# A change to a kernel

A Trainium2 kernel in raw Bass. Each change is traced through the code before it is run; then its result is given, and at the end why.

## The inputs

From the reference program:

~~~python
D_MODEL = 1024
BATCH = 1
SEQ = 256
DEPTH = 2
POOL_WIDTH = D_MODEL // 4
POOL_WINDOWS = (2, 4, 8, 16)
POOL_GROUPS = len(POOL_WINDOWS)
POOL_GROUP_DIM = POOL_WIDTH // POOL_GROUPS
CONV_WIDTH = D_MODEL // 4
CONV_K = 3
HEAD_DIM = 64
ATTN_HEADS = 8
ATTN_WIDTH = ATTN_HEADS * HEAD_DIM
ROPE_DIM = HEAD_DIM // 4
ROPE_THETA = 500000.0
MOBA_BLOCK = 256
MOBA_TOPK = 3
Q_CHUNK = 32
N_BRANCH = 3
IN_WIDTH = POOL_WIDTH + 3 * CONV_WIDTH + 3 * ATTN_WIDTH + N_BRANCH * D_MODEL
D_FF = -(-8 * D_MODEL // (3 * 256)) * 256
EPS = 1e-6
NEG = -1e30
POS_OFFSET_MAX = 1024
CHUNK = 64
Q_BLOCK = 128
MLA_HEADS = 8
DIFF_HEADS = 4
FOX_HEADS = 4
D_MIX = (MLA_HEADS + DIFF_HEADS + FOX_HEADS) * HEAD_DIM
MLA_Q_RANK = 384
MLA_KV_RANK = 256
MLA_NOPE = 64
MLA_ROPE = 32
MLA_V = HEAD_DIM
DIFF_QK = HEAD_DIM // 2
DIFF_V = HEAD_DIM
DIFF_ROT = DIFF_QK // 4
DIFF_W = DIFF_HEADS * HEAD_DIM
FOX_W = FOX_HEADS * HEAD_DIM
N_EXPERTS = 16
N_GROUPS = 4
GROUP_SIZE = N_EXPERTS // N_GROUPS
def setup_inputs(seed=0):
    out = dict(first_inputs(seed))
    for name, value in second_inputs(seed + 1).items():
        if name != "x":
            out[name + "_2"] = value
    return out
def setup_inputs(seed=0):
    import zlib
    import numpy as np
    out = dict(_drawn_inputs(seed))
    spreads = {}
    factors = {'q_norm_w': 4.896,
     'k_norm_w': 3.933,
     'mla_q_norm_g_2': 8.0,
     'mla_kv_norm_g_2': 6.269,
     'diff_lam_q1_2': 3.51,
     'diff_lam_k1_2': 6.007,
     'diff_subln_g_2': 2.831}
    for name, (base, spread) in spreads.items():
        noise = np.random.default_rng([zlib.crc32(name.encode()), seed]).standard_normal(out[name].shape)
        drawn = base * np.exp(spread * noise) if base else spread * noise
        out[name] = jnp.asarray(drawn.astype(out[name].dtype))
    for name, factor in factors.items():
        out[name] = (out[name] * factor).astype(out[name].dtype)
    return out
~~~

## The kernel

This version passes the check below. Parts that the changes do not touch are left out, as marked.

~~~python
from contextlib import ExitStack
import numpy as np
import concourse.bass as bass
from concourse import mybir
F32 = mybir.dt.float32
F32R = mybir.dt.float32r
I32 = mybir.dt.int32
ALU = mybir.AluOpType
ACT = mybir.ActivationFunctionType
AX = mybir.AxisListType
P = 128
T = 256
D = 1024
KD = D // P
NT = T // P
LAYERS = 2
COLS = 512
UNITS = 4 * COLS
RAW = 3
SPLIT = 3
EPS = 1e-6
HEADS = 8
HD = 64
ROT = 16
# ... lines 25 to 53 left out
G_LAYER = len(RING1)
# ... lines 55 to 73 left out
MH, MQ, MN = 8, 96, 64
DH, DW, DROT = 4, 32, 8
FH, FW = 4, 66
NE, FE = 16, 512
ALPHA = (2 * LAYERS) ** 0.25
CAP = 64
# ... lines 80 to 84 left out
S2_OUT = S2_UKV + 2
S2_MOE = S2_OUT + 4
# ... lines 87 to 96 stand in the diff
J2_MOE = J2_OUT + 2
# ... lines 98 to 102 left out
AJ = MH + 2 * DH + FH
JOBS = [MH + i for i in range(2 * DH)] + list(range(MH)) + [MH + 2 * DH + i for i in range(FH)]
FIRST_DIFF, FIRST_MLA, FIRST_FOX = 0, 2 * DH, 2 * DH + MH
# ... lines 106 to 116 left out
    def __init__(self, sem, per, prime=0, per2=0):
        self.sem, self.per, self.prime, self.per2 = sem, per, prime, per2
    def at(self, l, k):
        return self.sem, l * self.per + (k + self.prime)
    def at2(self, l, k):
        return self.sem, l * self.per2 + (k + self.prime + LAYERS * self.per)
# ... lines 123 to 144 left out
def constants():
    ident = np.eye(P, dtype=np.float32)
# ... lines 147 to 162 left out
    return {"c_fold": fold, "c_ident": ident, "c_mask": mask, "c_mask2": mask2, "c_tri": tri, "c_count": count.reshape(P, 2 * T),
            "c_slot": rows(np.tile(np.arange(1, CAP + 1), 2).astype(np.float32)), "c_freq": rows(freq), "c_order": rows(order), "c_lam": rows(lam)}
def program(nc, A, out):
    with ExitStack() as top:
        def sb(name, shape, dt=F32, ctx=top):
            return ctx.enter_context(nc.sbuf_tensor(name, shape, dt))
        def sem(name):
            return top.enter_context(nc.semaphore(name))
        def counted(name, per, prime=0, per2=0):
            return Count(sem(name), per, prime, per2)
        gp = top.enter_context(nc.psum_tensor("gp", [P, 2, NT, COLS], F32))
        mp = top.enter_context(nc.psum_tensor("mp", [P, 4, COLS], F32))
# ... lines 175 to 183 left out
        xt_lo = sb("xt_lo", [P, KD, T], F32R, ctx=turned)
        turned.close()
# ... lines 186 to 193 stand in the diff
        NF = (ROT + KR + DROT) // 2
# ... lines 195 to 244 left out
        two = ExitStack()
# ... lines 246 to 251 left out
        h_lo = sb("h_lo", [P, NT, D], F32R, ctx=two)
# ... lines 253 to 257 left out
        subg = sb("subg", [P, LAYERS, HD], ctx=two)
# ... lines 259 to 265 stand in the diff
        lamt = sb("lamt", [P, 2, DW], ctx=two)
# ... lines 267 to 271 left out
        pr = sb("pr", [P, NT, IN2], ctx=two)
# ... lines 273 to 275 left out
# ... lines 276 to 282 stand in the diff
# ... lines 283 to 293 left out
        dg = sb("dg", [P, NT, NE], ctx=two)
        slots = sb("slots", [P, 2 * CAP], ctx=two)
        key = sb("key", [P, NT, NE], ctx=two)
# ... lines 297 to 306 left out
        sc2 = sb("sc2", [P, 3, 3 * P], ctx=heads)
        pt2 = sb("pt2", [P, 3 * P], ctx=heads)
# ... lines 309 to 332 stand in the diff
# ... lines 333 to 358 left out
# ... lines 359 to 371 stand in the diff
# ... lines 372 to 395 left out
# ... lines 396 to 408 stand in the diff
# ... lines 409 to 417 left out
        y_taken = counted("y_taken", 0, 0, 4)
        chosen = counted("chosen", 0, 0, 1)
        chosen_sum = counted("chosen_sum", 0, 0, 1)
# ... lines 421 to 439 stand in the diff
        v_chain = sem("v_chain")
# ... lines 441 to 478 left out
        def expert_weights(l, e, i):
            if i < 4:
                rows = A["exp_w_gate_2" if i % 2 == 0 else "exp_w_up_2"][l, e, 4 * P * (i // 2):4 * P * (i // 2 + 1), :]
# ... lines 482 to 487 left out
# ... lines 488 to 499 stand in the diff
            return S2_MOE + (EXP_UNITS - 6 + i if e == NE - 1 else 6 * e + 4 + i)
# ... lines 501 to 522 left out
        MOD_BANK = (0, 1, 0, 0, 0, 2)
        MOD_COL = (0, 0, 0, 0, KD, 0)
        bank_gu, bank_y, bank_tr, bank_xg = gp[:, 0, 0, :], gp[:, 0, 1, :], gp[:, 1, 0, :], gp[:, 1, 1, :]
# ... lines 526 to 533 stand in the diff
        def chunks_of_tile(bank):
            return bank.rearrange("p (k t) -> p k t", k=4)
# ... lines 536 to 539 left out
        def _(sp):
            sp.dma_start(ident[:, :], A["c_ident"]).then_inc(ident_in, 16)
            sp.dma_start(crows[:, :], A["c"][0].rearrange("(a p) -> a p", p=P)).then_inc(c_in, 16)
# ... lines 543 to 562 left out
            for l in range(LAYERS):
                for g, item in enumerate(RING1):
# ... lines 565 to 569 left out
                    if item[0] == "ada" and item[1] >= 6 * ADA:
                        sp.sem_inc(column_0, 1)
                        if l < LAYERS - 1:
                            load_group(item, l, g)
                        else:
                            sp.sem_inc(landed[g % RAW].sem, 16)
                    else:
                        load_group(item, l, g)
            for l in range(LAYERS):
# ... lines 579 to 587 stand in the diff
                for s in range(S2_MOE):
# ... lines 589 to 659 left out
        def _(act):
# ... lines 661 to 820 left out
            for l in range(LAYERS):
                def split(s, l=l):
                    _, units, cols = weights2(s, l)
                    part, there, _, before = ring2(s)
# ... lines 825 to 834 left out
                def take(q, dst):
                    act.wait_ge(*w_used.at2(l, job2_end(q) + 1))
                    act.activation(dst, gp[:, q % 2, 0, 0:dst.shape[-1]], ACT.Copy).then_inc(pair_free[q % 2].sem, 1)
# ... lines 838 to 841 left out
                def attend(i):
                    if turned_here(i):
                        act.wait_ge(*t2_done.at2(l, turn_of(i) + 1))
                        w = turn_width(i)
# ... lines 846 to 861 stand in the diff
# ... lines 862 to 919 left out
                for b in (1, 3):
                    act.wait_ge(*tr_done.at2(l, X2_H + b + 1))
                    act.activation(xf[:, 2 * b:2 * b + 2, :], chunks(mp[:, b, :]), ACT.Copy).then_inc(xf_act.sem, 1)
# ... lines 923 to 925 left out
                def last_use(e, i):
# ... lines 927 to 948 stand in the diff
# ... lines 949 to 951 left out
                def every_expert():
                    with act.Fori(0, NE) as e:
                        act.wait_ge(*gu_done.at2(l, e + 1))
# ... lines 955 to 961 stand in the diff
# ... lines 962 to 964 left out
                with act.Else():
# ... lines 966 to 972 stand in the diff
                    split(1, l + 1)
        @block.vector
        def _(dve):
            chain = [0]
            def link(ins, base=0):
                chain[0] += 1
# ... lines 979 to 985 stand in the diff
                dve.wait_ge(*landed[g % RAW].at(l, 16 * (g // RAW + 1)))
# ... lines 987 to 1434 left out
            for l in range(LAYERS):
# ... lines 1436 to 1458 left out
                def attend(i):
# ... lines 1460 to 1477 stand in the diff
                                dst = oa[:, t, HD * job:HD * (job + 1)]
                            elif job < MH + 2 * DH:
# ... lines 1480 to 1483 left out
# ... lines 1484 to 1490 stand in the diff
# ... lines 1491 to 1495 left out
                    dve.tensor_reduce(lame[:, :], lamt[:, :, :], AX.X, ALU.add).then_inc(lam_sum.sem, 1)
# ... lines 1497 to 1537 left out
# ... lines 1538 to 1544 stand in the diff
                    if stage == 2:
                        lk(dve.tensor_reduce(rt[:, 0:pairs].rearrange("p (t h) -> p t h", t=NT), od[:, :, :].rearrange("p t (h d) -> p t h d", d=HD), AX.X, ALU.add))
                        dve.tensor_scalar(rv[:, 0:pairs], rt[:, 0:pairs], 1.0 / HD, EPS, ALU.mult, ALU.add).then_inc(rv2_ready.sem, 1)
                    if stage == 3:
                        reciprocal_root(pairs, rs2_ready.at2(l, 2), lk)
                        lk(dve.tensor_tensor(d1h, d1h, rr[:, 0:pairs].rearrange("p (t h) -> p t h", t=NT).unsqueeze(3).broadcast_to((P, NT, DH, HD)), ALU.mult))
                        dve.tensor_tensor(d1h, d1h, subc[:, :].unsqueeze(1).unsqueeze(1).broadcast_to((P, NT, DH, HD)), ALU.mult).then_inc(oa_ready.sem, 1)
# ... lines 1552 to 1683 left out
                lk(dve.tensor_scalar(many[:, :], many[:, :], float(CAP), None, ALU.is_gt))
                dve.tensor_copy(dense_i[:, :], many[:, :]).then_inc(flag_ready.sem, 1)
# ... lines 1686 to 1724 stand in the diff
                        for j in range(2):
                            ins = dve.scalar_tensor_tensor(out=by_pairs(cen[:, t, :], j), in0=in_pairs(x[:, t, :], j), scalar=ALPHA,
                                                           in1=by_pairs(y, j), op0=ALU.mult, op1=ALU.add)
                            ins.then_inc(y_taken.sem, 1)
                    dve.wait_ge(*y_taken.at2(l, 4))
# ... lines 1730 to 1734 left out
                def every_expert():
# ... lines 1736 to 1744 left out
                    with dve.Fori(0, NE) as e:
# ... lines 1746 to 1754 left out
                        for n in range(2):
                            ys = cen[:, :, COLS * n:COLS * (n + 1)]
# ... lines 1757 to 1763 stand in the diff
# ... lines 1764 to 1773 left out
        def _(pe):
# ... lines 1775 to 1977 left out
            for l in range(LAYERS):
# ... lines 1979 to 2031 left out
                def scores(j):
                    w = job_width(JOBS[j])
# ... lines 2034 to 2058 stand in the diff
                    if turned_here(i):
# ... lines 2060 to 2064 left out
                for s in range(S2_UQ):
# ... lines 2066 to 2073 left out
                    if s == 8:
                        pe.wait_ge(*mla_ready.at2(l, 1))
                        for b in range(3):
                            turn(mp[:, b, :], pr, 2 * P * b, 2 if b < 2 else 1).then_inc(tr_done.sem, 1)
# ... lines 2078 to 2081 left out
                    attend(s - S2_UQ + 1)
# ... lines 2083 to 2089 stand in the diff
                attend(AJ + 2)
                pe.wait_ge(*ft_lo.at2(l, X2_O + 2))
                product(S2_OUT)
# ... lines 2093 to 2099 stand in the diff
                product(S2_OUT + 2, (0,)).then_inc(tile_done.sem, 1)
                product(S2_OUT + 3, (0,)).then_inc(tile_done.sem, 1)
# ... lines 2102 to 2129 left out
                for t in range(NT):
                    mm = pe.matmul(small[:, 2 * NE:3 * NE], ones[:, :], picked[:, t, :], start=t == 0, stop=t == 1)
                mm.then_inc(chosen_sum.sem, 1)
# ... lines 2133 to 2143 stand in the diff
                        part, there, read, before = ring2(unit_at(e, i + n))
                        pe.wait_ge(*there.at2(l, 16 * (before + 1)))
                        units.append((parts_of(part, 4, COLS), read))
                    for c in range(4):
                        for n, (w, read) in enumerate(units):
                            columns = slice(CAP * order[n], CAP * (order[n] + 1))
                            mm = pe.matmul(bank[columns, :], a[:, chunk0 + c, column0:column0 + CAP], w[:, c, :],
                                           start=first and c == 0, stop=last and c == 3)
# ... lines 2152 to 2158 stand in the diff
                        part, there, read, before = ring2(unit_at(e, i))
                        pe.wait_ge(*there.at2(l, 16 * (before + 1)))
                        w = parts_of(part, 2, D)
                        for c in range(2):
                            chunk = 2 * (i - 4) + c
                            for n in range(2):
                                mm = pe.matmul(bank_y[CAP * n:CAP * (n + 1), :], ag[:, CAP * chunk:CAP * (chunk + 1)], w[:, c, COLS * n:COLS * (n + 1)],
                                               start=chunk == 0, stop=chunk == 3)
# ... lines 2167 to 2207 stand in the diff
                        pe.wait_ge(*ax_ready.at2(l, e))
                        gate_up(e, 0)
# ... lines 2210 to 2215 stand in the diff
                        down(e - 1)
# ... lines 2217 to 2219 left out
                    scatter(NE - 1).then_inc(y_done.sem, 1)
                    for c in (gu_done, ab2_turned, down_done):
                        pe.sem_inc(c.sem, NE)
                def every_expert():
                    for e in range(NE):
                        pe.wait_ge(*y_added.at2(l, e + 1))
                        for i in range(6):
# ... lines 2227 to 2233 left out
                            part, there, read, before = ring2(unit_at(e, i))
# ... lines 2235 to 2248 left out
                            if i in (3, 5):
                                done = (gu_done, down_done)[i // 5]
                                mm.then_inc(done.sem, 1)
                                pe.wait_ge(*done.at2(l, e + 1))
# ... lines 2253 to 2259 stand in the diff
                dense = pe.value_load(dense_i[0:1, 0:1], min_val=0, max_val=1)
# ... lines 2261 to 2269 left out
def kernel(**inputs):
# ... lines 2271 to 2278 left out
    for name, a in arrays.items():
        A[name.removeprefix("in_")] = nc.dram_tensor(name, a.shape, mybir.dt.from_np(a.dtype), kind="ExternalInput").ap()
# ... lines 2281 to 2283 left out
~~~

## The check

Each version is built for the chip and then run in the instruction-level simulator with its race detector on. The run must end, and the outputs must be finite and agree with the reference within bounds. A version can fail by a data race, a semaphore race, a deadlock, NaN or inf, wrong values, a read of memory that it has not written, or a refusal by the build. The simulator fills memory that was never written with NaN and refuses most reads of bytes that still belong to an earlier tile.

## Change 1, to the kernel above

~~~diff
--- before.py
+++ after.py
@@ -87,10 +87,13 @@
 S2_LAYER = S2_MOE
 assert S2_MOE % SPLIT == 0 and SPLIT == RAW
 EXP_UNITS = 6 * NE
-DEEP = 4 * RAW
-TURNS = EXP_UNITS // DEEP
-assert EXP_UNITS % DEEP == 0
-GROUP = 8
+LATE = 2
+SLOTS = LATE + 4 * RAW
+def slot_uses(m):
+    return len(range(m, EXP_UNITS, SLOTS))
+GROUP = 4
+GROUPS = NE // GROUP
+PAIRS = KD // 2
 J2_UQ = IN2_JOBS
 J2_UKV = J2_UQ + 2
 J2_OUT = J2_UKV + 2
@@ -186,8 +189,12 @@
         xfs = ExitStack()
         xf = sb("xf", [P, KD, T], ctx=xfs)
         xfs.close()
-        xg_first = sb("xg_first", [P, KD, GROUP * CAP])
-        ft = sb("ft", [P, 2, 2 * T])
+        xg = sb("xg", [P, 2, KD, GROUP * CAP])
+        fts = ExitStack()
+        ft = sb("ft", [P, 2, 2 * T], ctx=fts)
+        fts.close()
+        yx_hi = sb("yx_hi", [P, COLS], F32R)
+        yx_lo = sb("yx_lo", [P, COLS], F32R)
         ident = sb("ident", [P, P])
         ones = sb("ones", [P, P])
         mask = sb("mask", [P, 3 * P])
@@ -259,7 +266,10 @@
         fbias = sb("fbias", [P, LAYERS, FH], ctx=two)
         rw = sb("rw", [P, KD, 32], ctx=two)
         fold = sb("fold", [P, NE], ctx=two)
-        lparts = sb("lparts", [P, T], ctx=two)
+        routed = ExitStack()
+        lparts = sb("lparts", [P, T], ctx=routed)
+        routed.close()
+        back = sb("back", [P, T], F32R, ctx=two)
         rbias = sb("rbias", [P, NE], ctx=two)
         cgc = sb("cgc", [P, CQ + CKV], ctx=two)
         subc = sb("subc", [P, HD], ctx=two)
@@ -276,7 +286,7 @@
         rt1 = sb("rt1", [P, NT * MH * KR], ctx=latent)
         rt2 = sb("rt2", [P, NT * MH * KR], ctx=latent)
         latent.close()
-        xg_second = sb("xg_second", [P, KD, GROUP * CAP], ctx=two)
+        raw_late = sb("raw_late", [P, LATE, UNITS], ctx=two)
         nmax2 = sb("nmax2", [P, 3, NT], ctx=two)
         rsum2 = sb("rsum2", [P, 3, NT], ctx=two)
         rinv2 = sb("rinv2", [P, 3, NT], ctx=two)
@@ -309,24 +319,25 @@
         heads.close()
         raw_more = sb("raw_more", [P, RAW, UNITS], ctx=two)
         h_hi = sb("h_hi", [P, NT, D], F32R, ctx=two)
-        pick = sb("pick", [P, NT, GROUP * CAP], F32R, ctx=two)
+        pick = sb("pick", [P, 2, NT, GROUP * CAP], F32R, ctx=two)
         two.close()
         sg2, ab2 = pr[:, :, 0:COLS], pr[:, :, COLS:2 * COLS]
-        ag, yx = pr[:, 0, COLS:COLS + 4 * CAP], pr[:, 0, D:D + COLS]
+        ag = pr[:, 0, COLS:COLS + 4 * CAP]
         gx, ax = pr[0:CAP, 1, 0:COLS], pr[0:CAP, 1, COLS:D]
-        place = pr[:, :, D + COLS:D + COLS + 2 * CAP]
-        xg = (xg_first, xg_second)
-        back = cgc[:, 0:T]
+        gate_rows = pr[:, 0, D:D + 2 * GROUP * CAP].rearrange("p (b n) -> p b n", b=2)
+        gated = pr[:, 1, D:D + NT * GROUP * CAP].rearrange("p (t n) -> p t n", t=NT)
         oa = cen
         merged = u[:, :, 3 * COLS:5 * COLS]
         o = u[:, :, 0:COLS]
         stationary = {"xt": (xt_hi, xt_lo), "bt": (bt_hi, bt_lo), "at": (at_hi, at_lo)}
-        landed = [counted(f"landed{i}", 16 * G_LAYER // RAW, 0, 16 * (S2_MOE // RAW + TURNS)) for i in range(RAW)]
-        raw_read = [counted(f"raw_read{i}", G_LAYER // RAW, 1, S2_MOE // RAW + TURNS) for i in range(RAW)]
-        landed_more = [counted(f"landed_more{i}", 0, 0, 16 * TURNS) for i in range(RAW)]
-        more_read = [counted(f"more_read{i}", 0, 1, TURNS) for i in range(RAW)]
-        landed_deep = [counted(f"landed_deep{i}", 0, 0, 16 * TURNS) for i in range(2 * RAW)]
-        deep_read = [counted(f"deep_read{i}", 0, 1, TURNS) for i in range(2 * RAW)]
+        landed = [counted(f"landed{i}", 16 * G_LAYER // RAW, 0, 16 * (S2_MOE // RAW + slot_uses(LATE + i))) for i in range(RAW)]
+        raw_read = [counted(f"raw_read{i}", G_LAYER // RAW, 1, S2_MOE // RAW + slot_uses(LATE + i)) for i in range(RAW)]
+        landed_late = [counted(f"landed_late{i}", 0, 0, 16 * slot_uses(i)) for i in range(LATE)]
+        late_read = [counted(f"late_read{i}", 0, 1, slot_uses(i)) for i in range(LATE)]
+        landed_more = [counted(f"landed_more{i}", 0, 0, 16 * slot_uses(LATE + RAW + i)) for i in range(RAW)]
+        more_read = [counted(f"more_read{i}", 0, 1, slot_uses(LATE + RAW + i)) for i in range(RAW)]
+        landed_deep = [counted(f"landed_deep{i}", 0, 0, 16 * slot_uses(LATE + 2 * RAW + i)) for i in range(2 * RAW)]
+        deep_read = [counted(f"deep_read{i}", 0, 1, slot_uses(LATE + 2 * RAW + i)) for i in range(2 * RAW)]
         hi_done = counted("hi_done", S_LAYER, 0, S2_LAYER)
         w_used = counted("w_used", S_LAYER, SPLIT, S2_LAYER)
         pair_free = [counted(f"pair_free{p}", 2 * PAIR_USES[p], 2, 2 * PAIR2_USES[p]) for p in range(2)]
@@ -359,13 +370,13 @@
         pct_done = counted("pct_done", 1)
         pct_taken = counted("pct_taken", 3)
         pads_zero = counted("pads_zero", 2)
-        s_done = counted("s_done", HEADS)
-        s_max = counted("s_max", HEADS)
-        e_done = counted("e_done", 2 * HEADS)
-        pt_done = counted("pt_done", HEADS)
-        pt_taken = counted("pt_taken", HEADS)
-        o_done = counted("o_done", HEADS)
-        o_taken = counted("o_taken", HEADS)
+        s_done = counted("s_done", HEADS, 0, AJ)
+        s_max = counted("s_max", HEADS, 0, AJ)
+        e_done = counted("e_done", 2 * HEADS, 0, 2 * AJ)
+        pt_done = counted("pt_done", HEADS, 0, AJ)
+        pt_taken = counted("pt_taken", HEADS, 0, AJ)
+        o_done = counted("o_done", HEADS, 0, AJ)
+        o_taken = counted("o_taken", HEADS, 0, AJ)
         pooled = counted("pooled", 1)
         gates_ready = counted("gates_ready", 6)
         merged_ready = counted("merged_ready", 2)
@@ -396,13 +407,6 @@
         km_ready = counted("km_ready", 0, 0, 1)
         t2_done = counted("t2_done", 0, 0, TURNED)
         t2_taken = counted("t2_taken", 0, 0, TURNED)
-        s2_done = counted("s2_done", 0, 0, AJ)
-        s2_max = counted("s2_max", 0, 0, AJ)
-        e2_done = counted("e2_done", 0, 0, 2 * AJ)
-        p2_done = counted("p2_done", 0, 0, AJ)
-        p2_taken = counted("p2_taken", 0, 0, AJ)
-        o2_done = counted("o2_done", 0, 0, AJ)
-        o2_taken = counted("o2_taken", 0, 0, AJ)
         oa_ready = counted("oa_ready", 0, 0, 1)
         logits_done = counted("logits_done", 0, 0, 1)
         rsc_ready = counted("rsc_ready", 0, 0, 1)
@@ -421,19 +425,22 @@
         flag_ready = counted("flag_ready", 0, 0, 1)
         flag_seen = sem("flag_seen")
         loads = sem("loads")
-        pick_ready = counted("pick_ready", 0, 0, NT * NE // GROUP)
-        gathered = counted("gathered", 0, 0, 2 * KD)
-        xg_dve = counted("xg_dve", 0, 0, KD // 2 + KD)
-        xg_act = counted("xg_act", 0, 0, KD // 2)
+        pick_ready = counted("pick_ready", 0, 0, NT * GROUPS)
+        gathered = counted("gathered", 0, 0, PAIRS * GROUPS)
+        xg_dve = counted("xg_dve", 0, 0, PAIRS // 2 + PAIRS * (GROUPS - 1))
+        xg_act = counted("xg_act", 0, 0, PAIRS // 2)
+        gated_ready = counted("gated_ready", 0, 0, GROUPS)
+        gates_summed = counted("gates_summed", 0, 0, GROUPS)
+        gate_rows_ready = counted("gate_rows_ready", 0, 0, GROUPS)
         hh_ready = counted("hh_ready", 0, 0, 2)
         hl_ready = counted("hl_ready", 0, 0, 2)
         silux = counted("silux", 0, 0, NE)
         ax_ready = counted("ax_ready", 0, 0, NE)
-        place_ready = counted("place_ready", 0, 0, NE)
         ax_turned = counted("ax_turned", 0, 0, NE)
-        back_ready = counted("back_ready", 0, 0, NE)
+        back_ready = counted("back_ready", 0, 0, 2 * NE)
         ag_ready = counted("ag_ready", 0, 0, NE)
-        yx_ready = counted("yx_ready", 0, 0, NE)
+        yx_hi_ready = counted("yx_hi_ready", 0, 0, NE)
+        yx_lo_ready = counted("yx_lo_ready", 0, 0, NE)
         y_done = counted("y_done", 0, 0, 1)
         out_done = sem("out_done")
         rows_free = sem("rows_free")
@@ -488,12 +495,17 @@
         def ring2(n):
             if n < S2_MOE:
                 return raw[:, n % RAW], landed[n % RAW], raw_read[n % RAW], n // RAW
-            turns, m = divmod(n - S2_MOE, DEEP)
+            turns, m = divmod(n - S2_MOE, SLOTS)
+            if m < LATE:
+                return raw_late[:, m], landed_late[m], late_read[m], turns
+            m -= LATE
             if m < RAW:
                 return raw[:, m], landed[m], raw_read[m], S2_MOE // RAW + turns
             if m < 2 * RAW:
                 return raw_more[:, m - RAW], landed_more[m - RAW], more_read[m - RAW], turns
             return raw_deep[:, m - 2 * RAW], landed_deep[m - 2 * RAW], deep_read[m - 2 * RAW], turns
+        def tokens_of(group, c):
+            return xg[:, group % 2, 2 * c:2 * c + 2, :].rearrange("p k n -> p (k n)")
         def unit_at(e, i):
             if i < 4:
                 return S2_MOE + (i if e == 0 else 6 * e - 2 + i)
@@ -526,8 +538,8 @@
         small = bank_tr
         turned_banks = [mp[:, b, :] for b in range(4)]
         out_banks = [gp[:, 0, 0, :], gp[:, 0, 1, :], mp[:, 2, :], mp[:, 3, :]]
-        first_banks = (bank_xg, bank_tr, bank_y, bank_gu, bank_xg, bank_tr, bank_y, bank_xg)
-        assert NE == 2 * GROUP and KD == GROUP and GROUP * CAP == COLS
+        first_banks = (bank_gu, bank_y, bank_tr, bank_xg)
+        assert PAIRS == GROUP and 2 * GROUP * CAP == COLS
         abt = sg2
         def chunks(bank):
             return bank.rearrange("p (k t) -> p k t", k=2)
@@ -579,9 +591,12 @@
                 def load(n, src):
                     part, there, read, before = ring2(n)
                     units, cols = src.shape[1:]
-                    if n == S2_MOE + RAW:
+                    if n == S2_MOE:
+                        sp.wait_ge(*km_ready.at2(l, 1))
+                        sp.wait_ge(*w_used.at2(l, S2_OUT))
+                    if n == S2_MOE + LATE + RAW:
                         sp.wait_ge(*oa_ready.at2(l, 1))
-                    if n == S2_MOE + 2 * RAW:
+                    if n == S2_MOE + LATE + 2 * RAW:
                         sp.wait_ge(*w_used.at2(l, S2_MOE))
                     sp.wait_ge(*read.at2(l, before))
                     sp.dma_start(parts_of(part, units, cols), src).then_inc(there.sem, 16)
@@ -846,16 +861,16 @@
                         act.activation(qkt[0:w, turn_of(i) % 2, :], mp[0:w, 0, :], ACT.Copy).then_inc(t2_taken.sem, 1)
                     j = i - 2
                     if 0 <= j < AJ:
-                        act.wait_ge(*s2_max.at2(l, j + 1))
+                        act.wait_ge(*s_max.at2(l, j + 1))
                         if j >= 3:
-                            act.wait_ge(*o2_taken.at2(l, j - 2))
+                            act.wait_ge(*o_taken.at2(l, j - 2))
                         for t, (a, b) in enumerate(((0, P), (P, 3 * P))):
                             act.activation(sc2[:, j % 3, a:b], sc2[:, j % 3, a:b], ACT.Exp, bias=nmax2[:, j % 3, t:t + 1],
-                                           accum_out=rsum2[:, j % 3, t:t + 1]).then_inc(e2_done.sem, 1)
+                                           accum_out=rsum2[:, j % 3, t:t + 1]).then_inc(e_done.sem, 1)
                     j = i - 3
                     if 0 <= j < AJ:
-                        act.wait_ge(*p2_done.at2(l, j + 1))
-                        act.activation(pt2[:, :], mp[:, 2, 0:3 * P], ACT.Copy).then_inc(p2_taken.sem, 1)
+                        act.wait_ge(*pt_done.at2(l, j + 1))
+                        act.activation(pt2[:, :], mp[:, 2, 0:3 * P], ACT.Copy).then_inc(pt_taken.sem, 1)
                 high_x(X2_IN)
                 for s in range(S2_UQ):
                     split(s + 2)
@@ -927,22 +942,28 @@
                     _, _, read, before = ring2(unit_at(e, i))
                     return read.at2(l, before + 1)
                 def take_turned(e):
-                    act.wait_ge(*ax_turned.at2(l, e + 1))
-                    act.activation(back, bank_tr[:, T:2 * T], ACT.Copy).then_inc(back_ready.sem, 1)
-                    act.activation(ag, bank_tr[:, 0:T], ACT.Copy).then_inc(ag_ready.sem, 1)
+                    act.wait_ge(*ag_ready.at2(l, e + 1))
+                    for half in range(2):
+                        act.activation(back[CAP * half:CAP * (half + 1), :], bank_tr[0:CAP, T:2 * T], ACT.Copy).then_inc(back_ready.sem, 1)
+                def take_gates(group):
+                    act.wait_ge(*gates_summed.at2(l, group + 1))
+                    act.activation(gate_rows[:, group % 2, :], bank_xg[:, 0:GROUP * CAP], ACT.Copy).then_inc(gate_rows_ready.sem, 1)
                 def silu_x(e):
                     act.wait_ge(*last_use(e, 3))
                     act.activation(gx, bank_gu[CAP:2 * CAP, :], ACT.Silu).then_inc(silux.sem, 1)
                 def result(e):
                     act.wait_ge(*last_use(e, 5))
-                    act.activation(yx, bank_y, ACT.Copy).then_inc(yx_ready.sem, 1)
+                    act.activation(yx_hi[:, :], bank_y, ACT.Copy).then_inc(yx_hi_ready.sem, 1)
                 def gathered_experts():
-                    for c in range(1, KD, 2):
+                    for c in range(1, PAIRS, 2):
                         act.wait_ge(*gathered.at2(l, c + 1))
-                        act.activation(xg[0][:, c, :], first_banks[c], ACT.Copy).then_inc(xg_act.sem, 1)
+                        act.activation(tokens_of(0, c), first_banks[c], ACT.Copy).then_inc(xg_act.sem, 1)
+                    take_gates(0)
                     silu_x(0)
                     for e in range(1, NE):
                         take_turned(e - 1)
+                        if e % GROUP == 2 and e // GROUP + 1 < GROUPS:
+                            take_gates(e // GROUP + 1)
                         silu_x(e)
                         result(e - 1)
                     take_turned(NE - 1)
@@ -955,7 +976,7 @@
                         act.activation(sg2, gp[:, 0, :, :], ACT.Silu).then_inc(silu2_done.sem, 1)
                         act.wait_ge(*ab2_turned.at2(l, e + 1))
                         act.activation(abt, mp[:, 0:2, :], ACT.Copy).then_inc(abt_taken.sem, 1)
-                    for c, n in ((silux, NE), (back_ready, NE), (ag_ready, NE), (yx_ready, NE), (xg_act, KD // 2)):
+                    for c, n in ((silux, NE), (back_ready, 2 * NE), (yx_hi_ready, NE), (xg_act, PAIRS // 2), (gate_rows_ready, GROUPS)):
                         act.sem_inc(c.sem, n)
                 act.wait_ge(*flag_ready.at2(l, 1))
                 act.sem_inc(loads, 1)
@@ -966,7 +987,7 @@
                     every_expert()
                 if l < LAYERS - 1:
                     for slot_read in deep_read:
-                        act.wait_ge(*slot_read.at2(l, TURNS))
+                        act.wait_ge(*slot_read.at2(l, slot_read.per2))
                     split(0, l + 1)
                 layer_norm_root(rv2_ready.at2(l, 5))
                 if l < LAYERS - 1:
@@ -979,7 +1000,7 @@
                 assert chain[0] < CHAIN
                 ins.then_inc(v_chain, 1)
                 dve.wait_ge(v_chain, base + chain[0])
-            for slot_read in more_read + deep_read:
+            for slot_read in late_read + more_read + deep_read:
                 dve.sem_inc(slot_read.sem, slot_read.prime)
             def ada(n, g, l, lk):
                 vec, i = divmod(n, ADA)
@@ -1460,18 +1481,18 @@
                     j = i - 1
                     if 0 <= j < AJ:
                         scale, m = job_operands(JOBS[j])[3:]
-                        dve.wait_ge(*s2_done.at2(l, j + 1))
+                        dve.wait_ge(*s_done.at2(l, j + 1))
                         if j >= 3:
-                            dve.wait_ge(*p2_done.at2(l, j - 2))
+                            dve.wait_ge(*pt_done.at2(l, j - 2))
                         lk(dve.scalar_tensor_tensor(out=sc2[:, j % 3, :], in0=mp[:, 1, 0:3 * P], scalar=scale,
                                                     in1=m[:, :], op0=ALU.mult, op1=ALU.add))
                         dve.tensor_reduce(nmax2[:, j % 3, 0:1], sc2[:, j % 3, 0:P], AX.X, ALU.max, negate=True)
-                        dve.tensor_reduce(nmax2[:, j % 3, 1:2], sc2[:, j % 3, P:3 * P], AX.X, ALU.max, negate=True).then_inc(s2_max.sem, 1)
+                        dve.tensor_reduce(nmax2[:, j % 3, 1:2], sc2[:, j % 3, P:3 * P], AX.X, ALU.max, negate=True).then_inc(s_max.sem, 1)
                     j = i - 4
                     if 0 <= j < AJ:
-                        dve.wait_ge(*e2_done.at2(l, 2 * j + 2))
+                        dve.wait_ge(*e_done.at2(l, 2 * j + 2))
                         lk(dve.reciprocal(rinv2[:, j % 3, :], rsum2[:, j % 3, :]))
-                        dve.wait_ge(*o2_done.at2(l, j + 1))
+                        dve.wait_ge(*o_done.at2(l, j + 1))
                         job = JOBS[j]
                         for t in range(NT):
                             if job < MH:
@@ -1484,7 +1505,7 @@
                             ins = dve.tensor_scalar(dst, mp[:, 3, HD * t:HD * (t + 1)], rinv2[:, j % 3, t:t + 1], None, ALU.mult)
                             if t == 0:
                                 lk(ins)
-                        ins.then_inc(o2_taken.sem, 1)
+                        ins.then_inc(o_taken.sem, 1)
                 def small_parameters():
                     dve.wait_ge(params2_in, PARAMS2)
                     lk(dve.tensor_copy(cgc[:, :], cg[:, l:l + 1, :].rearrange("p a n -> p (a n)")))
@@ -1538,7 +1559,7 @@
                 pairs = NT * DH
                 def difference(stage):
                     if stage == 0:
-                        dve.wait_ge(*o2_taken.at2(l, FIRST_MLA))
+                        dve.wait_ge(*o_taken.at2(l, FIRST_MLA))
                         lk(dve.scalar_tensor_tensor(out=d1, in0=od[:, :, :], scalar=nlam[:, :], in1=d1, op0=ALU.mult, op1=ALU.add))
                     if stage == 1:
                         lk(dve.tensor_tensor(od[:, :, :], d1, d1, ALU.mult))
@@ -1686,39 +1707,66 @@
                 lk(dve.tensor_tensor(key[:, :, :], small[:, 0:NT * NE].rearrange("p (t n) -> p t n", t=NT),
                                      rank[:, :, :].rearrange("p (t g) i -> p t (g i)", t=NT), ALU.mult))
                 def select(group):
-                    if group:
-                        dve.wait_ge(*gathered.at2(l, KD * group))
+                    if group >= 2:
+                        dve.wait_ge(*ax_turned.at2(l, GROUP * (group - 1)))
                     shape = (P, GROUP, CAP)
                     for t in range(NT):
-                        dve.tensor_tensor(pick[:, t, :].rearrange("p (r n) -> p r n", r=GROUP),
+                        dve.tensor_tensor(pick[:, group % 2, t, :].rearrange("p (r n) -> p r n", r=GROUP),
                                           slots[:, 0:CAP].unsqueeze(1).broadcast_to(shape),
                                           key[:, t, GROUP * group:GROUP * (group + 1)].unsqueeze(2).broadcast_to(shape),
                                           ALU.is_equal).then_inc(pick_ready.sem, 1)
+                def gate_slots(group):
+                    if group:
+                        dve.wait_ge(*gates_summed.at2(l, group))
+                    dve.wait_ge(*pick_ready.at2(l, NT * (group + 1)))
+                    shape = (P, GROUP, CAP)
+                    for t in range(NT):
+                        ins = dve.tensor_tensor(gated[:, t, :].rearrange("p (r n) -> p r n", r=GROUP),
+                                                pick[:, group % 2, t, :].bitcast(F32).rearrange("p (r n) -> p r n", r=GROUP),
+                                                dg[:, t, GROUP * group:GROUP * (group + 1)].unsqueeze(2).broadcast_to(shape), ALU.mult)
+                    ins.then_inc(gated_ready.sem, 1)
                 select(0)
-                def select_gates(e):
-                    if e:
-                        dve.wait_ge(*ax_turned.at2(l, e))
-                    for t in range(NT):
-                        ins = dve.tensor_scalar(place[:, t, :], slots[:, :], key[:, t, e:e + 1], dg[:, t, e:e + 1],
-                                                ALU.is_equal, ALU.mult)
-                    ins.then_inc(place_ready.sem, 1)
                 def take_tokens(group, c, bank):
-                    dve.wait_ge(*gathered.at2(l, KD * group + c + 1))
-                    dve.tensor_copy(xg[group][:, c, :], bank).then_inc(xg_dve.sem, 1)
+                    dve.wait_ge(*gathered.at2(l, PAIRS * group + c + 1))
+                    dve.tensor_copy(tokens_of(group, c), bank).then_inc(xg_dve.sem, 1)
                 def gate_up(e):
                     _, _, read, before = ring2(unit_at(e, 3))
                     dve.wait_ge(*read.at2(l, before + 1))
                     dve.wait_ge(*silux.at2(l, e + 1))
                     dve.tensor_tensor(ax, gx, bank_gu[0:CAP, :], ALU.mult).then_inc(ax_ready.sem, 1)
+                def gate_turned(e):
+                    dve.wait_ge(*ax_turned.at2(l, e + 1))
+                    dve.wait_ge(*gate_rows_ready.at2(l, e // GROUP + 1))
+                    r = CAP * (e % GROUP)
+                    gate = gate_rows[:, (e // GROUP) % 2, r:r + CAP].unsqueeze(1).broadcast_to((P, 4, CAP))
+                    dve.tensor_tensor(ag.rearrange("p (c n) -> p c n", c=4), bank_tr[:, 0:T].rearrange("p (c n) -> p c n", c=4),
+                                      gate, ALU.mult).then_inc(ag_ready.sem, 1)
+                def low_result(e):
+                    dve.wait_ge(*yx_hi_ready.at2(l, e + 1))
+                    dve.tensor_tensor(yx_lo[:, :], bank_y, yx_hi[:, :].bitcast(F32), ALU.subtract).then_inc(yx_lo_ready.sem, 1)
                 def gathered_experts():
-                    for c in range(0, KD, 2):
+                    for c in range(0, PAIRS, 2):
                         take_tokens(0, c, first_banks[c])
+                    gate_slots(0)
                     select(1)
-                    for e in range(NE):
-                        select_gates(e)
+                    gate_up(0)
+                    take_tokens(1, 0, bank_xg)
+                    for e in range(1, NE):
+                        if e >= 2:
+                            low_result(e - 2)
+                        gate_turned(e - 1)
+                        following = e // GROUP + 1
+                        if following < GROUPS:
+                            if e % GROUP == 0:
+                                select(following)
+                            if e % GROUP == 1:
+                                gate_slots(following)
                         gate_up(e)
-                        if e < KD:
-                            take_tokens(1, e, bank_xg)
+                        if following < GROUPS:
+                            take_tokens(following, e % GROUP, bank_xg)
+                    low_result(NE - 2)
+                    gate_turned(NE - 1)
+                    low_result(NE - 1)
                     dve.wait_ge(*y_done.at2(l, 1))
                     for t in range(NT):
                         y = mp[:, 2 * t:2 * t + 2, :].rearrange("p a n -> p (a n)")
@@ -1757,7 +1805,8 @@
                             dve.tensor_tensor(ys, ys, gp[:, n, :, :], ALU.add).then_inc(y_halves.sem, 1)
                         dve.wait_ge(*y_halves.at2(l, e * 2 + 2))
                         dve.sem_inc(y_added.sem, 1)
-                    for c, n in ((pick_ready, NT * (NE // GROUP - 1)), (xg_dve, KD // 2 + KD), (ax_ready, NE), (place_ready, NE), (y_taken, 4)):
+                    for c, n in ((pick_ready, NT * (GROUPS - 1)), (xg_dve, PAIRS // 2 + PAIRS * (GROUPS - 1)), (gated_ready, GROUPS),
+                                 (ax_ready, NE), (ag_ready, NE), (yx_lo_ready, NE), (y_taken, 4)):
                         dve.sem_inc(c.sem, n)
                 dve.wait_ge(*flag_ready.at2(l, 1))
                 dve.sem_inc(loads, 1)
@@ -2034,25 +2083,25 @@
                     r = DW * ((j - FIRST_DIFF) % TOGETHER) if FIRST_DIFF <= j < FIRST_MLA else 0
                     pe.wait_ge(*t2_taken.at2(l, turn_of(j) + 1))
                     if j:
-                        pe.wait_ge(*s2_max.at2(l, j))
+                        pe.wait_ge(*s_max.at2(l, j))
                     qk = qkt[r:r + w, turn_of(j) % 2, :]
                     pe.matmul(mp[:, 1, 0:P], qk[:, 0:P], qk[:, T:T + P], start=True, stop=True)
-                    pe.matmul(mp[:, 1, P:3 * P], qk[:, P:T], qk[:, T:2 * T], start=True, stop=True).then_inc(s2_done.sem, 1)
+                    pe.matmul(mp[:, 1, P:3 * P], qk[:, P:T], qk[:, T:2 * T], start=True, stop=True).then_inc(s_done.sem, 1)
                 def turn_p(j):
-                    pe.wait_ge(*e2_done.at2(l, 2 * j + 2))
+                    pe.wait_ge(*e_done.at2(l, 2 * j + 2))
                     if j:
-                        pe.wait_ge(*p2_taken.at2(l, j))
+                        pe.wait_ge(*pt_taken.at2(l, j))
                     for a in range(3):
                         mm = pe.transpose(mp[:, 2, P * a:P * (a + 1)], sc2[:, j % 3, P * a:P * (a + 1)], ident[:, :])
-                    mm.then_inc(p2_done.sem, 1)
+                    mm.then_inc(pt_done.sem, 1)
                 def weigh(j):
-                    pe.wait_ge(*p2_taken.at2(l, j + 1))
+                    pe.wait_ge(*pt_taken.at2(l, j + 1))
                     if j:
-                        pe.wait_ge(*o2_taken.at2(l, j))
+                        pe.wait_ge(*o_taken.at2(l, j))
                     v = job_operands(JOBS[j])[2]
                     pe.matmul(mp[:, 3, 0:HD], pt2[:, 0:P], v[:, 0, :], start=True, stop=True)
                     pe.matmul(mp[:, 3, HD:2 * HD], pt2[:, P:2 * P], v[:, 0, :], start=True, stop=False)
-                    pe.matmul(mp[:, 3, HD:2 * HD], pt2[:, 2 * P:3 * P], v[:, 1, :], start=False, stop=True).then_inc(o2_done.sem, 1)
+                    pe.matmul(mp[:, 3, HD:2 * HD], pt2[:, 2 * P:3 * P], v[:, 1, :], start=False, stop=True).then_inc(o_done.sem, 1)
                 def attend(i):
                     if 0 <= i - 1 < AJ:
                         scores(i - 1)
@@ -2083,7 +2132,7 @@
                 for i in range(BETWEEN, AJ + 1):
                     attend(i)
                 pe.wait_ge(*pair_free[0].at2(l, 10))
-                pe.wait_ge(*o2_taken.at2(l, FIRST_FOX))
+                pe.wait_ge(*o_taken.at2(l, FIRST_FOX))
                 for b in range(2):
                     turn(out_banks[b], oa, 2 * P * b).then_inc(tr_done.sem, 1)
                 attend(AJ + 1)
@@ -2093,7 +2142,7 @@
                 attend(AJ + 3)
                 product(S2_OUT + 1)
                 pe.wait_ge(*oa_ready.at2(l, 1))
-                pe.wait_ge(*o2_taken.at2(l, AJ))
+                pe.wait_ge(*o_taken.at2(l, AJ))
                 for b in range(2, 4):
                     turn(out_banks[b], oa, 2 * P * b).then_inc(tr_done.sem, 1)
                 pe.wait_ge(*ft_lo.at2(l, X2_O + 4))
@@ -2133,11 +2182,21 @@
                 def gather(group, c, bank):
                     if c == 0:
                         pe.wait_ge(*pick_ready.at2(l, NT * (group + 1)))
+                    for k in range(2):
+                        for t in range(NT):
+                            for h in (h_hi, h_lo):
+                                mm = pe.matmul(bank[:, GROUP * CAP * k:GROUP * CAP * (k + 1)], h[:, t, P * (2 * c + k):P * (2 * c + k + 1)],
+                                               pick[:, group % 2, t, :], start=t == 0 and h is h_hi, stop=t == 1 and h is h_lo)
+                    mm.then_inc(gathered.sem, 1)
+                def sum_gates(group):
+                    pe.wait_ge(*gated_ready.at2(l, group + 1))
+                    if group == 0:
+                        pe.wait_ge(*xg_act.at2(l, PAIRS // 2))
+                    else:
+                        pe.wait_ge(*xg_dve.at2(l, PAIRS // 2 + PAIRS * (group - 1) + 2))
                     for t in range(NT):
-                        for h in (h_hi, h_lo):
-                            mm = pe.matmul(bank, h[:, t, P * c:P * (c + 1)], pick[:, t, :],
-                                           start=t == 0 and h is h_hi, stop=t == 1 and h is h_lo)
-                    mm.then_inc(gathered.sem, 1)
+                        mm = pe.matmul(bank_xg[:, 0:GROUP * CAP], ones[:, :], gated[:, t, :], start=t == 0, stop=t == NT - 1)
+                    mm.then_inc(gates_summed.sem, 1)
                 def side_by_side(e, i, a, chunk0, column0, order, bank, first, last):
                     units = []
                     for n in range(2):
@@ -2152,7 +2211,7 @@
                             if c == 3:
                                 mm.then_inc(read.sem, 1)
                 def gate_up(e, half):
-                    side_by_side(e, 2 * half, xg[e // GROUP], 4 * half, CAP * (e % GROUP), (1, 0), bank_gu, half == 0, half == 1)
+                    side_by_side(e, 2 * half, xg[:, (e // GROUP) % 2], 4 * half, CAP * (e % GROUP), (1, 0), bank_gu, half == 0, half == 1)
                 def down(e):
                     pe.wait_ge(*ag_ready.at2(l, e + 1))
                     for i in range(4, 6):
@@ -2167,41 +2226,47 @@
                         mm.then_inc(read.sem, 1)
                 def turn_gathered(e):
                     pe.wait_ge(*ax_ready.at2(l, e + 1))
-                    pe.wait_ge(*place_ready.at2(l, e + 1))
+                    r = CAP * (e % GROUP)
                     for t in range(NT):
-                        pe.transpose(bank_tr[:, T + P * t:T + P * (t + 1)], place[:, t, :], ident[:, :])
+                        pe.transpose(bank_tr[0:CAP, T + P * t:T + P * (t + 1)],
+                                     pick[:, (e // GROUP) % 2, t, r:r + CAP].bitcast(F32), ident[:, :])
                     for c in range(4):
                         mm = pe.transpose(bank_tr[:, CAP * c:CAP * (c + 1)], ax[:, P * c:P * (c + 1)], ident[0:CAP, 0:CAP])
                     mm.then_inc(ax_turned.sem, 1)
                 def scatter(e):
-                    pe.wait_ge(*yx_ready.at2(l, e + 1))
-                    pe.wait_ge(*back_ready.at2(l, e + 1))
+                    pe.wait_ge(*yx_hi_ready.at2(l, e + 1))
+                    pe.wait_ge(*yx_lo_ready.at2(l, e + 1))
+                    pe.wait_ge(*back_ready.at2(l, 2 * e + 2))
                     for t in range(NT):
-                        for half in range(2):
-                            rows = slice(CAP * half, CAP * (half + 1))
-                            mm = pe.matmul(mp[:, 2 * t + half, :], back[rows, P * t:P * (t + 1)], yx[rows, :], start=e == 0, stop=e == NE - 1)
+                        for y in (yx_hi, yx_lo):
+                            for half in range(2):
+                                rows = slice(CAP * half, CAP * (half + 1))
+                                mm = pe.matmul(mp[:, 2 * t + half, :], back[rows, P * t:P * (t + 1)], y[rows, :],
+                                               start=e == 0 and y is yx_hi, stop=e == NE - 1 and y is yx_lo)
                     return mm
                 def tokens_ready(e, half):
                     if e == 0:
-                        pe.wait_ge(*xg_act.at2(l, 2 * half + 2))
-                        pe.wait_ge(*xg_dve.at2(l, 2 * half + 2))
-                    if e == GROUP:
-                        pe.wait_ge(*xg_dve.at2(l, 4 * half + 8))
+                        pe.wait_ge(*xg_act.at2(l, half + 1))
+                        pe.wait_ge(*xg_dve.at2(l, half + 1))
+                    elif e % GROUP == 0:
+                        pe.wait_ge(*xg_dve.at2(l, PAIRS // 2 + PAIRS * (e // GROUP - 1) + 2 * half + 2))
                 def next_group(e):
-                    if e < KD:
-                        pe.wait_ge(*xg_dve.at2(l, KD // 2 + e))
-                        gather(1, e, bank_xg)
+                    group, c = e // GROUP + 1, e % GROUP
+                    if group < GROUPS:
+                        if c or group > 1:
+                            pe.wait_ge(*xg_dve.at2(l, PAIRS // 2 + PAIRS * (group - 1) + c))
+                        if c in (0, 2):
+                            pe.wait_ge(*gate_rows_ready.at2(l, group if c == 0 else group + 1))
+                        gather(group, c, bank_xg)
                 def gathered_experts():
                     pe.wait_ge(*hl_ready.at2(l, NT))
-                    for c in range(KD):
-                        if c >= 4:
-                            before = first_banks[:c].index(first_banks[c]) if c < 7 else 4
-                            taken = xg_act if before % 2 else xg_dve
-                            pe.wait_ge(*taken.at2(l, before // 2 + 1))
+                    for c in range(PAIRS):
                         gather(0, c, first_banks[c])
-                    for half in range(2):
-                        tokens_ready(0, half)
-                        gate_up(0, half)
+                    tokens_ready(0, 0)
+                    gate_up(0, 0)
+                    sum_gates(0)
+                    tokens_ready(0, 1)
+                    gate_up(0, 1)
                     next_group(0)
                     for e in range(1, NE):
                         tokens_ready(e, 0)
@@ -2210,6 +2275,8 @@
                         if e >= 2:
                             scatter(e - 2)
                         turn_gathered(e - 1)
+                        if e % GROUP == 2 and e // GROUP + 1 < GROUPS:
+                            sum_gates(e // GROUP + 1)
                         tokens_ready(e, 1)
                         gate_up(e, 1)
                         next_group(e)
@@ -2253,7 +2320,7 @@
                                 pe.sem_inc(read.sem, 1)
                             else:
                                 mm.then_inc(read.sem, 1)
-                    for c, n in ((gathered, 2 * KD), (ax_turned, NE), (y_done, 1)):
+                    for c, n in ((gathered, PAIRS * GROUPS), (gates_summed, GROUPS), (ax_turned, NE), (y_done, 1)):
                         pe.sem_inc(c.sem, n)
                 pe.wait_ge(*flag_ready.at2(l, 1))
                 pe.sem_inc(loads, 1)
~~~

### Trace

1. Hunks in order.
- Constants: `LATE=2`, `SLOTS=14`, `GROUP=4`, `GROUPS=4`, `PAIRS=4`.
- `xg` [P,2,8,256] replaces `xg_first` and `xg_second`. `ft` is freed, and F32R `yx_hi`, `yx_lo` follow it. F32R `back` follows the freed `lparts`. `raw_late` follows `latent`.
- `pick` gets two halves. `gate_rows` and `gated` are views of `pr`.
- Ring counters use `slot_uses`. The `*2_*` attention semaphores merge into the first set. New counters are added.
- `ring2`, `tokens_of`, `first_banks` and the SP load waits change.
- ACT: `take_turned`, `take_gates`, `result`. DVE: `gate_slots`, `gate_turned`, `low_result`. PE: `gather`, `sum_gates`, `turn_gathered`, `scatter`, `next_group`. The dense-branch increments change.

2. Space. `xg` is 16 KiB, the size of `xg_first`. `yx_hi` plus `yx_lo` is 4 KiB, the size of `ft`. `back` is 1 KiB, the size of `lparts`. `raw_late` is 2×2048×4 = 16 KiB, the size of `xg_second`. `pick` stays 2·2·256·4 = 4 KiB. There is no growth.

3. Ring. 96 = 6·14 + 12, so slots 0–11 have 7 uses and slots 12–13 have 6. `deep_read[i]` is slot 8+i. At l=0, `at2(l, per2)` gives per2+1, which is the prime plus all reads. `late_read` is primed in the DVE loop. The `raw_more` and `raw_deep` guards move by `LATE`, matching `ring2`. `raw_late` overlays the latent buffers, and its first load waits on `km_ready` and `w_used` at `S2_OUT`. The latent readers are left out.

4. Merged semaphores. `at2` adds `LAYERS*per` = 16 (32 for `e_done`), which is the first part's total. The waits land on the same events as before.

5. Counts per layer. `gathered` is 4+12 = 16. `xg_dve` is 2+1+11 = 14 (e=1..11). `gated_ready` fires at the start and at e=1,5,9. `take_gates` and `sum_gates` fire at the start and at e=2,6,10. `pick_ready` totals 8: the dense branch adds 6 to the 2 from `select(0)`. All agree with the declared constants.

6. Start-up. `sum_gates(0)` writes `bank_xg`, whose reader is ACT c=3, and waits `xg_act` 2. `gate_up(0,0)` writes `bank_gu` after `xg_dve` 1, its reader. `bank_tr` (c=2) is read under `xg_dve` 2, which `tokens_ready(0,1)` waits on before any transpose. `bank_y` is released by `xg_act` 1. `next_group(0)` waits `gate_rows_ready` 1. No cycle arises: `gate_slots(0)` needs only `pick_ready` 2.

7. `bank_xg` later. `sum_gates(1)` at e=2 waits `xg_dve` 4, the copy of (1,1). `gather(1,2)` waits `gate_rows_ready` 2. At e=4, `gather(2,0)` waits `xg_dve` 6. ACT's `take_gates(1)` comes before `silu_x(2)`, and PE's `sum_gates(1)` comes before `gate_up(2,1)`, so neither blocks. `gated_ready` 2 comes from DVE at e=1, after `ax_turned` 1. The bank has one user at a time.

8. Can DVE overwrite `xg` early? `take_tokens(2,0)` writes half 0, chunks 0–1, after `gathered` 9. That matmul follows `gate_up(3,·)` on PE, and the Trainium skill, "PSUM — Partial Sum Buffer", says matmuls complete in program order. `select(2)` waits `ax_turned` 4, which covers the transposes of `pick` and the group-0 gathers. `gated` is rewritten only after `gates_summed`.

9. `gate_rows` half 0 is rewritten by `take_gates(2)` at e=6. Its last reader is `gate_turned(3)`, and ACT has already waited on `ag_ready` 6. Closed.

10. `bank_tr`. DVE reads columns 0:T after `ax_turned`, and ACT reads after `ag_ready`, so the two are serial. Does PE's next `turn_gathered(e)` wait for ACT's copies of e−1? For e≥2 in loop terms, `scatter(e-2)` precedes `turn_gathered(e-1)` and waits `back_ready` 2(e−2)+2, which covers both copies of expert e−2. `down(e-2)` waited on `ag_ready`. The `back` semaphore takes two increments from one in-order engine. The rewrite in `take_turned(e)` follows `ax_turned` e+1, which comes after `scatter(e-1)`. The read `bank_tr[0:CAP, T:2T]` is exactly what the transposes write.

11. `ag` is written by `gate_turned(e)` after `ax_turned` e+1. `down(e-1)` closes the previous loop trip on PE, so it comes earlier.

12. `bank_y` now has two readers. `down(e-1)` at the end of trip e follows `scatter(e-2)` in the same trip, which waits `yx_lo_ready` e−1. That covers both readers. For the tail, the order of `down(15)` against `scatter(14)` is in left-out lines 2217–2219. `yx_hi` is rewritten by `result(e-1)` after the last read increment of `down(e-1)`, which follows `scatter(e-2)`. `yx_lo` is chained behind `yx_hi_ready`.

13. Deadlock check at e=2. DVE runs `low_result(0)`, which needs `result(0)`, which needs `down(0)` at the end of PE trip 1, which needs `ag_ready` 1 from DVE trip 1. Before `result(0)`, ACT needs `silu_x(1)`, after `gate_up(1,1)`. PE trip 2 waits `ax_ready` 2 and `yx_lo_ready` 1. DVE issues `gate_up(1)` in trip 1 and `low_result(0)` first in trip 2. The loop advances.

14. `scatter` in PSUM. Halves 0 and 1 are different row tiles writing different banks `mp[:, 2t+half]`. The PSUM page forbids only different row tiles in one bank. Hi and lo of one half share a row tile. `start` occurs once per bank. In `gather`, k=1's `start` clears bits only after k=0's group has closed.

15. Operand legality. The F32R matmuls in `scatter` write all 128 partitions, with `back` and `yx` starting on the same partition. ACT writes F32R `back` across a partition shift of 64. In `low_result` and `gate_turned`, one input is in PSUM. In `gate_slots`, both SBUF inputs start at partition 0. `pick` is produced as F32R and is read through `.bitcast(F32)` by an fp32 transpose. Whether an F32R matmul may use a 64-row tile at partition 64, the Trainium skill does not say.

16. Values. The gate is now applied per slot column to the transposed activations, as a column sum of pick×dg, and `back` holds 0/1. The product matches the old one, and empty slots get gate 0. The hi/lo split keeps precision.

17. Overlays. `yx_*` over `ft` is written after the routing, well past the `ft_lo` stages. `back` over `lparts` is written after `flag_ready`. The next layer's write to `lparts` is left out, and it depends on `x` after `y_done`. The views need `IN2` ≥ 1536, and that constant is not printed. The old `yx` already reached D+COLS = 1536.

18. No fault follows from the printed lines. The riskiest new access is PE rewriting `bank_y` while DVE reads it, closed by `pe.wait_ge(*yx_lo_ready.at2(l, e + 1))` in `scatter`. The remaining risks are the unseen guards for `raw_late` and the F32R row tile. The version is expected to pass.

Verdict before the run: it passes the check (chance of passing: 66 in 100).

### Result

The version passed the check.

## Why change 1 passed

A near version failed with a data race:

~~~text
PsumBankConflict: PSUM bank conflict (core 0): DVE READ(gp) and the earlier Activation READ(gp) both use PSUM bank 2, partitions 0-31, and nothing orders them: the earlier instruction is Activation instruction #473 and engine DVE is only synchronized with Activation instructions through #471.
Prior Instruction I-2104 : ACT Activation out=[dt.float32r@back_set+16384:[[256, 64], [1, 256]]] in=[dt.float32@gp_set+1280:[[2048, 64], [1, 256]], 0, 1, 0] func=ActivationFunctionType.Copy  update:S[back_ready]++1
[cut]
~~~

From that version to this one:

~~~diff
--- before.py
+++ after.py
@@ -943,5 +943,5 @@
                     return read.at2(l, before + 1)
                 def take_turned(e):
-                    act.wait_ge(*ax_turned.at2(l, e + 1))
+                    act.wait_ge(*ag_ready.at2(l, e + 1))
                     for half in range(2):
                         act.activation(back[CAP * half:CAP * (half + 1), :], bank_tr[0:CAP, T:2 * T], ACT.Copy).then_inc(back_ready.sem, 1)
~~~

The place that could most easily break is `bank_tr = gp[:, 1, 0, :]`, the third 512-column bank of `gp`, which the message calls bank 2. Before the change ACT alone read both halves of it in `take_turned`, under one wait on `ax_turned`. The change moves the read of `bank_tr[:, 0:T]` to DVE (`gate_turned`), while ACT still copies `bank_tr[0:CAP, T:2 * T]` into `back`.

The deciding rule is in the Trainium skill, "PSUM — Partial Sum Buffer": two engines on one bank × 32-partition quadrant collide, read against read and at disjoint columns too. The message applies the same rule.

`act.wait_ge(*ag_ready.at2(l, e + 1))` keeps it right. `ag_ready` is incremented by the DVE `tensor_tensor` that reads the bank, so ACT's copies start only after that read completes. The wait on `ax_turned` is still covered, because DVE waits on it first.

The near version had ACT wait on `ax_turned`, the same count DVE waits on, so both readers were released together. I-2104 is the copy into `back`: offset 1280 = 1024 + 256, partitions 0–63, updating `back_ready`. The message is cut before it names the DVE instruction; the only printed DVE read of this bank released by `ax_turned` is `gate_turned`, whose 128 partitions include 0–31. By the skill page such a collision raises an error and corrupts reads on trn2; a chip run is not run.

The trace in hindsight. Step 10 decided it: "DVE reads columns 0:T after `ax_turned`, and ACT reads after `ag_ready`, so the two are serial." That is the line the near version lacked, though step 18 ranked `bank_y` riskier. Steps 3, 12 and 17 rested on left-out lines (the latent readers, the tail order of `down(15)` and `scatter(14)`, the next layer's write to `lparts`, `IN2`); the run met no race or bad read there. Step 15's doubt on the F32R 64-row tile at partition 64 is settled for the build and simulator only; on a chip it is not run.

To carry over. When a change splits the evacuation of one PSUM bank between ACT and DVE, check that one read is ordered after the other, as here by a wait on the semaphore incremented by the other's read, and that the two are not merely released together by the producer's; disjoint columns on the same quadrant do not separate them.
